# A change to a kernel

A Trainium2 kernel in Tile for eight cores. Each change is traced through the code before it is run; then its result is given, and at the end why.

## The inputs

From the reference program:

~~~python
D_MODEL = 1024
BATCH = 1
SEQ = 256
DEPTH = 2
N_A_LAYERS = DEPTH // 2
N_B_LAYERS = DEPTH - N_A_LAYERS
POOL_WINDOWS = (2, 4, 8, 16)
N_POOL_GROUPS = len(POOL_WINDOWS)
POOL_GROUP = D_MODEL // N_POOL_GROUPS
HEAD_DIM = 64
N_HEADS = D_MODEL // HEAD_DIM
MOBA_BLOCK = 256
MOBA_TOPK = 3
Q_BLOCK = 128
NUM_BUCKETS = 32
MAX_DISTANCE = 128
D_FF = -(-8 * D_MODEL // (3 * 256)) * 256
EPS = 1e-6
kernel_name = 'yoco_pool_moba_hybrid'
_drawn_inputs = setup_float32
def setup_float32(seed: int = 0) -> dict:
    key = jax.random.key(0)
    ks = jax.random.split(key, 14)
    f32 = jnp.float32
    nrm = lambda k, shape: jax.random.normal(k, shape, f32)
    x = nrm(ks[0], (BATCH, SEQ, D_MODEL))
    norm_mixer = 1.0 + 0.05 * nrm(ks[1], (DEPTH, D_MODEL))
    norm_ffn = 1.0 + 0.05 * nrm(ks[2], (DEPTH, D_MODEL))
    pool_w = nrm(ks[3], (N_A_LAYERS, N_POOL_GROUPS, POOL_GROUP, POOL_GROUP)) * POOL_GROUP ** -0.5
    pool_scale = 1.0 + 0.05 * nrm(ks[4], (N_A_LAYERS, D_MODEL))
    kv_norm = 1.0 + 0.05 * nrm(ks[5], (D_MODEL,))
    w_kv = nrm(ks[6], (D_MODEL, 2 * D_MODEL)) * D_MODEL ** -0.5
    w_q = nrm(ks[7], (N_B_LAYERS, D_MODEL, D_MODEL)) * D_MODEL ** -0.5
    w_o = nrm(ks[8], (N_B_LAYERS, D_MODEL, D_MODEL)) * D_MODEL ** -0.5
    rel_bias = 0.5 * nrm(ks[9], (NUM_BUCKETS, N_HEADS))
    w_gate_up = nrm(ks[10], (DEPTH, D_MODEL, 2 * D_FF)) * D_MODEL ** -0.5
    w_down = nrm(ks[11], (DEPTH, D_FF, D_MODEL)) * D_FF ** -0.5
    final_norm = 1.0 + 0.05 * nrm(ks[12], (D_MODEL,))
    return {'x': x, 'norm_mixer': norm_mixer, 'norm_ffn': norm_ffn, 'pool_w': pool_w,
            'pool_scale': pool_scale, 'kv_norm': kv_norm, 'w_kv': w_kv, 'w_q': w_q, 'w_o': w_o,
            'rel_bias': rel_bias, 'w_gate_up': w_gate_up, 'w_down': w_down, 'final_norm': final_norm}
def setup_float32(seed=0):
    import zlib
    import numpy as np
    out = dict(_drawn_inputs(seed))
    spreads = {}
    factors = {'kv_norm': 5.049}
    for name, (base, spread) in spreads.items():
        noise = np.random.default_rng([zlib.crc32(name.encode()), seed]).standard_normal(out[name].shape)
        drawn = base * np.exp(spread * noise) if base else spread * noise
        out[name] = __import__('jax').numpy.asarray(drawn.astype(out[name].dtype))
    for name, factor in factors.items():
        out[name] = (out[name] * factor).astype(out[name].dtype)
    return out
def setup_inputs():
    return {k: jnp.asarray(v).astype(jnp.bfloat16) for k, v in setup_float32(0).items()}
~~~

## The kernel

This version passes the check below. Lines that stand in the diff are not repeated here, as marked.

~~~python
import numpy as np
import concourse.bass as bass
from concourse import mybir
A8 = ("core_a", "core_b", "hbm")
BF = mybir.dt.bfloat16
F32 = mybir.dt.float32
# ... lines 7 to 12 stand in the diff
FS = 352
EPS = 1e-6
NEG = -30000.0
FT = [(0, 128), (128, 128), (256, 96)]
WINS = (2, 4, 8, 16)
def input_shard_spec():
    return {
        "w_q": (None, None, A8),
        "w_o": (None, None, A8),
        "w_down": (None, A8, None),
        "rel_bias": (None, A8),
    }
def _consts():
    B = np.zeros((T, 4, T), np.float32)
    for g, w in enumerate(WINS):
        for t in range(T):
            s0 = max(t + 1 - w, 0)
            B[s0:t + 1, g, t] = 1.0 / (t + 1 - s0)
            B[t, g, t] -= 1.0
# ... lines 32 to 43 stand in the diff
    nf = np.maximum(n, 16).astype(np.float32)
    large = 16 + (np.log(nf / np.float32(16)).astype(np.float32) / np.float32(np.log(8.0)) * np.float32(16)).astype(np.int32)
    large = np.minimum(large, 31)
    bucket = np.where(n < 16, n, large)
    oh = np.zeros((33, 384), np.float32)
    for m in range(383):
        d = 255 - m
        if d >= 0:
            oh[bucket[d], m] = 1.0
        else:
            oh[32, m] = 1.0
    return cb, pair, oh
def kernel(tc, ins, outs):
    nc = tc.nc
    import ml_dtypes
    cb_np, pair_np, oh_np = _consts()
    cb_d = nc.inline_tensor(cb_np.astype(ml_dtypes.bfloat16), name="c_main")
    oh_d = nc.inline_tensor(oh_np.astype(ml_dtypes.bfloat16), name="c_oh")
    pair_d = nc.inline_tensor(pair_np, name="c_pair")
    scr = nc.dram_tensor("skew_scr", [128, 2, 384], BF)
# ... lines 64 to 383 stand in the diff
~~~

## The check

Each version is built for the chip and then run in the instruction-level simulator with its race detector on. The run must end, and the outputs must be finite and agree with the reference within bounds. A version can fail by a data race, a semaphore race, a deadlock, NaN or inf, wrong values, a read of memory that it has not written, or a refusal by the build. The simulator fills memory that was never written with NaN and refuses most reads of bytes that still belong to an earlier tile. Tile gives a tile its slot at its first write; tiles of one tag take their slots in the order in which the code first writes them, while other ready work may be reordered; a deadlock over slots is found when the kernel is built.

## Change 1, to the kernel above

~~~diff
--- before.py
+++ after.py
@@ -7,6 +7,7 @@
 ACT = mybir.ActivationFunctionType
 ALU = mybir.AluOpType
 AX = mybir.AxisListType
+ET = mybir.EngineType
 D = 1024
 T = 256
 FF = 2816
@@ -32,12 +33,10 @@
     b0 = B[0:128, :, 0:144].reshape(128, 576)
     b1 = B[128:256, :, 128:256].reshape(128, 512)
     ident = np.eye(128, dtype=np.float32)
-    sel = np.zeros((128, 2, 32), np.float32)
+    sel = np.zeros((128, 32), np.float32)
     for p in range(128):
-        a = p % 16
-        for b in range(2):
-            sel[p, b, 2 * a + b] = 1.0
-    cb = np.concatenate([ident, b0, b1, sel.reshape(128, 64)], axis=1)
+        sel[p, 2 * (p % 16)] = 1.0
+    cb = np.concatenate([ident, b0, b1, sel], axis=1)
     i = np.arange(128)
     pair = (i[:, None] % 32 == i[None, :] % 32).astype(np.float32)
     n = np.arange(T)
@@ -64,320 +63,361 @@
     out = outs[0]
     x_d = ins["x"][0]
     G8 = [list(range(8))]
-    with tc.sbuf_pool(name="sb", bufs=1) as sb, tc.sbuf_pool(name="wk", bufs=3) as wk, \
-            tc.psum_pool(name="ps", bufs=8) as psp:
+    V, S, PE, POOL = nc.vector, nc.scalar, nc.tensor, nc.gpsimd
+    with tc.sbuf_pool(name="sb", bufs=1) as sb:
         def st(shape, dt, name):
             return sb.tile(shape, dt, name=name)
-        def ps(shape=None, dt=F32):
-            return psp.tile(shape or [128, 512], dt, name="ps", tag="ps")
-        a2a0 = st([128, 8, T], BF, "a2a0")
-        xg1 = st([128, 8, T], BF, "xg1")
-        og = st([128, 8, T], BF, "og")
-        xg2 = st([128, 8, T], BF, "xg2")
-        a2a1 = st([128, 2, D], BF, "a2a1")
-        fin = st([128, 8, T], BF, "fin")
-        with tc.collective(replica_groups=G8, sems=6,
-                           shared_outs=[a2a0[:], xg1[:], og[:], xg2[:], a2a1[:], fin[:]]) as cc:
+        a2a0 = [st([128, 8, 128], BF, f"a2a0{s}") for s in range(2)]
+        xg1 = [st([128, 8, 128], BF, f"xg1{s}") for s in range(2)]
+        og = [st([128, 8, 128], BF, f"og{s}") for s in range(2)]
+        xg2 = [st([128, 8, 128], BF, f"xg2{s}") for s in range(2)]
+        a2a1 = [st([128, D], BF, f"a2a1{s}") for s in range(2)]
+        fin = [st([64, 8, T], BF, f"fin{s}") for s in range(2)]
+        bufs = a2a0 + xg1 + og + xg2 + a2a1 + fin
+        with tc.collective(replica_groups=G8, sems=12, shared_outs=[t[:] for t in bufs]) as cc:
             sem = cc.sems
             def exch(k, dst, src, **kw):
                 inc = cc.remote_dma_broadcast_einops(dst, src, remote_sem=sem[k], **kw)
                 cc.wait_inc(sem[k], inc, acquire=[dst])
-            x = st([128, 2, D], BF, "x")
-            for b in range(2):
-                nc.sync.dma_start(out=x[:, b, :], in_=x_d[b * 128:(b + 1) * 128, :])
-            cb = st([128, 1280], BF, "cb")
-            nc.scalar.dma_start(out=cb[:], in_=cb_d[:, :])
-            ident = cb[:, 0:128]
-            bm0 = cb[:, 128:704]
-            bm1 = cb[:, 704:1216]
-            sel = cb[:, 1216:1280].rearrange("p (b j) -> p b j", b=2)
-            vr = st([48, 128], BF, "vr")
-            nc.scalar.dma_start(out=vr[0:16, :], in_=ins["norm_mixer"].rearrange("l (k p) -> (l k) p", p=128))
-            nc.scalar.dma_start(out=vr[16:32, :], in_=ins["norm_ffn"].rearrange("l (k p) -> (l k) p", p=128))
-            nc.scalar.dma_start(out=vr[32:40, :], in_=ins["kv_norm"].rearrange("(k p) -> k p", p=128))
-            nc.scalar.dma_start(out=vr[40:48, :], in_=ins["pool_scale"].rearrange("l (k p) -> (l k) p", p=128))
-            pw = st([128, 4, 2, 256], BF, "pw")
-            nc.sync.dma_start(out=pw[:], in_=ins["pool_w"][0].rearrange("g (k p) e -> p g k e", p=128))
-            pid = nc.sync.partition_id()
-            wgu = [st([128, 8, 2 * FS], BF, f"wgu{l}") for l in range(2)]
-            wd = [st([128, 3, D], BF, f"wd{l}") for l in range(2)]
-            def load_ffn(l):
-                v = ins["w_gate_up"][l].rearrange("(k p) f -> p k f", p=128)
-                nc.sync.dma_start(out=wgu[l][:, :, 0:FS], in_=v[:, :, bass.ds(pid * FS, FS)])
-                nc.sync.dma_start(out=wgu[l][:, :, FS:2 * FS], in_=v[:, :, bass.ds(pid * FS + FF, FS)])
-                nc.sync.dma_start(out=wd[l][:, 0:2, :], in_=ins["w_down"][l][0:256, :].rearrange("(k p) d -> p k d", p=128))
-                nc.sync.dma_start(out=wd[l][0:96, 2, :], in_=ins["w_down"][l][256:352, :])
-            load_ffn(0)
-            wkv = st([128, 8, 2, 128], BF, "wkv")
-            kvv = ins["w_kv"].rearrange("(k p) f -> p k f", p=128)
-            nc.sync.dma_start(out=wkv[:, :, 0, :], in_=kvv[:, :, bass.ds(pid * 128, 128)])
-            nc.sync.dma_start(out=wkv[:, :, 1, :], in_=kvv[:, :, bass.ds(pid * 128 + D, 128)])
-            wq = st([128, 8, 128], BF, "wq")
-            nc.sync.dma_start(out=wq[:], in_=ins["w_q"][0].rearrange("(k p) f -> p k f", p=128))
-            wo = st([128, 8, 128], BF, "wo")
-            nc.sync.dma_start(out=wo[:], in_=ins["w_o"][0].rearrange("(k p) f -> p k f", p=128))
-            oh = st([33, 384], BF, "oh")
-            nc.sync.dma_start(out=oh[:], in_=oh_d[:, :])
-            rel = st([32, 2], BF, "rel")
-            nc.sync.dma_start(out=rel[:], in_=ins["rel_bias"][:, :])
-            pair = st([128, 128], F32, "pair")
-            nc.sync.dma_start(out=pair[:], in_=pair_d[:, :])
-            gfin = st([128, 256], BF, "gfin")
+            with tc.manual_schedule(engines={ET.PE, ET.Activation, ET.DVE, ET.Pool, ET.SP}):
+                body(tc, nc, ins, out, x_d, cb_d, oh_d, pair_d, scr, st, exch,
+                     a2a0, xg1, og, xg2, a2a1, fin)
+def body(tc, nc, ins, out, x_d, cb_d, oh_d, pair_d, scr, st, exch, a2a0, xg1, og, xg2, a2a1, fin):
+    V, S, PE, POOL = nc.vector, nc.scalar, nc.tensor, nc.gpsimd
+    x = [st([128, D], BF, f"x{s}") for s in range(2)]
+    cb = st([128, 1248], BF, "cb")
+    vr = st([40, 128], BF, "vr")
+    scr_row = st([1, D], BF, "scr_row")
+    pw = st([128, 4, 2, 256], BF, "pw")
+    nc.sync.dma_start(out=x[0][:], in_=x_d[0:128, :])
+    S.dma_start(out=cb[:], in_=cb_d[:, :])
+    nc.sync.dma_start(out=vr[0:16, :], in_=ins["norm_mixer"].rearrange("l (k p) -> (l k) p", p=128))
+    S.dma_start(out=scr_row[:], in_=ins["pool_scale"][:, :])
+    nc.sync.dma_start(out=pw[:], in_=ins["pool_w"][0].rearrange("g (k p) e -> p g k e", p=128))
+    nc.sync.dma_start(out=x[1][:], in_=x_d[128:256, :])
+    S.dma_start(out=vr[16:32, :], in_=ins["norm_ffn"].rearrange("l (k p) -> (l k) p", p=128))
+    S.dma_start(out=vr[32:40, :], in_=ins["kv_norm"].rearrange("(k p) -> k p", p=128))
+    pid = nc.sync.partition_id()
+    wgu = [st([128, 8, 2 * FS], BF, f"wgu{l}") for l in range(2)]
+    wd = [st([128, 3, D], BF, f"wd{l}") for l in range(2)]
+    def load_gu(l):
+        v = ins["w_gate_up"][l].rearrange("(k p) f -> p k f", p=128)
+        for j in range(2):
+            nc.sync.dma_start(out=wgu[l][:, :, FS * j:FS * j + FS], in_=v[:, :, bass.ds(pid * FS + FF * j, FS)])
+    def load_d(l):
+        nc.sync.dma_start(out=wd[l][:, 0:2, :], in_=ins["w_down"][l][0:256, :].rearrange("(k p) d -> p k d", p=128))
+        nc.sync.dma_start(out=wd[l][0:96, 2, :], in_=ins["w_down"][l][256:352, :])
+    load_gu(0)
+    load_d(0)
+    wqkv = st([128, 8, 384], BF, "wqkv")
+    kvv = ins["w_kv"].rearrange("(k p) f -> p k f", p=128)
+    nc.sync.dma_start(out=wqkv[:, :, 0:128], in_=ins["w_q"][0].rearrange("(k p) f -> p k f", p=128))
+    nc.sync.dma_start(out=wqkv[:, :, 128:256], in_=kvv[:, :, bass.ds(pid * 128, 128)])
+    nc.sync.dma_start(out=wqkv[:, :, 256:384], in_=kvv[:, :, bass.ds(pid * 128 + D, 128)])
+    oh = st([33, 384], BF, "oh")
+    nc.sync.dma_start(out=oh[:], in_=oh_d[:, :])
+    rel = st([32, 2], BF, "rel")
+    nc.sync.dma_start(out=rel[:], in_=ins["rel_bias"][:, :])
+    ident = cb[:, 0:128]
+    bm0 = cb[:, 128:704]
+    bm1 = cb[:, 704:1216]
+    sel = cb[:, 1216:1248]
+    ones = st([128, 128], BF, "ones")
+    V.memset(ones[:], 1.0)
+    mhalf = st([128, 2], F32, "mhalf")
+    V.memset(mhalf[:], -0.5)
+    dummy = st([128, 2], F32, "dummy")
+    V.memset(dummy[:], 1.0)
+    S.activation(dummy[:, 1:2], dummy[:, 0:1], ACT.Exp)
+    xs = [st([128, 8, 32], BF, f"xs{s}") for s in range(2)]
+    for s in range(2):
+        V.memset(xs[s][:], 0.0)
+    relb = st([33, 2, 128], BF, "relb")
+    V.memset(relb[:], NEG)
+    pidv = V.partition_id()
+    ms = st([128, 16], F32, "ms")
+    rr = st([128, 16], F32, "rr")
+    ss = st([128, 16], F32, "ss")
+    ncol = [0]
+    def rstd(src, mul):
+        i = ncol[0]
+        ncol[0] += 1
+        V.tensor_scalar(ms[:, i:i + 1], src, mul / D, mul * EPS, ALU.mult, ALU.add)
+        POOL.tensor_tensor(rr[:, i:i + 1], ms[:, i:i + 1], mhalf[:, 0:1], ALU.pow)
+        return rr[:, i:i + 1]
+    sq = [st([128, 8, 128], BF, f"sq{s}") for s in range(2)]
+    x1g = [st([128, 8, 128], BF, f"x1g{s}") for s in range(2)]
+    x1own = [st([128, 128], F32, f"x1own{s}") for s in range(2)]
+    with tc.psum_pool(name="pd", bufs=2) as pdp, tc.psum_pool(name="p0", bufs=4) as p0:
+        vps = p0.tile([128, 40], BF, name="p0", tag="p0")
+        PE.transpose(vps[:], vr[:], ident[0:40, 0:40])
+        gc = st([128, 40], F32, "gc")
+        V.tensor_copy(gc[:], vps[:])
+        gm0, gm1, gf0, gf1, gkv = [gc[:, 8 * i:8 * i + 8] for i in range(5)]
+        scb = pdp.tile([128, 4, 256], F32, name="pd", tag="pd")
+        for h in range(2):
+            PE.matmul(scb[:, 2 * h:2 * h + 2, :].rearrange("p a b -> p (a b)"), ones[0:1, :], scr_row[:, 512 * h:512 * h + 512], start=True, stop=True)
+        junk = [st([128, D], BF, f"junk{s}") for s in range(2)]
+        bs0 = st([128, 4, 144], BF, "bs0")
+        bs1 = st([128, 4, 128], BF, "bs1")
+        dT = [st([128, 8, 128], BF, f"dT{s}") for s in range(2)]
+        def evac2(dst, src0, src1):
+            S.copy(dst[:, 0:4, :], src0)
+            V.tensor_copy(dst[:, 4:8, :], src1)
+        S.activation(junk[0][:], x[0][:], ACT.Square, accum_out=ss[:, 0:1])
+        r0 = rstd(ss[:, 0:1], 1.0)
+        V.tensor_scalar(bs0[:].rearrange("p a b -> p (a b)"), bm0, r0, None, ALU.mult)
+        dp = [p0.tile([128, 4, 128], F32, name="p0", tag="p0") for _ in range(2)]
+        for k in range(8):
+            PE.matmul(dp[k // 4][:, k % 4, :], x[0][:, 128 * k:128 * k + 128], bs0[:, k // 2, 0:128], start=True, stop=True)
+        S.copy(dT[0][:, 0:4, :], dp[0][:])
+        S.copy(dT[0][:, 4:8, :], dp[1][:])
+        for g in range(4):
+            for kc in range(2):
+                k = 2 * g + kc
+                V.scalar_tensor_tensor(pw[:, g, kc, :], pw[:, g, kc, :], gm0[:, k:k + 1], scb[:, g, :], ALU.mult, ALU.mult)
+        S.activation(junk[1][:], x[1][:], ACT.Square, accum_out=ss[:, 1:2])
+        r1 = rstd(ss[:, 1:2], 1.0)
+        V.tensor_scalar(bs1[:].rearrange("p a b -> p (a b)"), bm1, r1, None, ALU.mult)
+        def x1_stage(s):
+            xp = pdp.tile([128, 8, 128], F32, name="pd", tag="pd")
             for g in range(4):
-                nc.sync.dma_start(out=gfin[32 * g:32 * g + 32, :],
-                                  in_=ins["final_norm"][256 * g:256 * g + 256].unsqueeze(0).to_broadcast([32, 256]))
-            load_ffn(1)
-            ones = st([128, 128], BF, "ones")
-            nc.vector.memset(ones[:], 1.0)
-            one1 = st([1, 1], F32, "one1")
-            nc.vector.memset(one1[:], 1.0)
-            epsc = st([128, 1], F32, "epsc")
-            nc.vector.memset(epsc[:], EPS)
-            dummy = st([128, 2], F32, "dummy")
-            nc.vector.memset(dummy[:], 1.0)
-            def table(func):
-                nc.scalar.activation(dummy[:, 1:2], dummy[:, 0:1], func)
-            table(ACT.Sqrt)
-            vps = ps([128, 48], BF)
-            nc.tensor.transpose(vps[:], vr[:], ident[0:48, 0:48])
-            gc = st([128, 48], F32, "gc")
-            nc.vector.tensor_copy(gc[:], vps[:])
-            gm0, gm1, gf0, gf1, gkv, psc = [gc[:, 8 * i:8 * i + 8] for i in range(6)]
-            ss0 = st([128, 2], F32, "ss0")
-            junk0 = st([128, D], BF, "junk0")
-            junk1 = st([128, D], BF, "junk1")
-            nc.scalar.activation(junk0[:], x[:, 0, :], ACT.Square, accum_out=ss0[:, 0:1])
-            nc.vector.scalar_tensor_tensor(junk1[:], x[:, 1, :], 1.0, x[:, 1, :], ALU.mult, ALU.mult, accum_out=ss0[:, 1:2])
-            r0 = st([128, 2], F32, "r0")
-            nc.scalar.activation(r0[:], ss0[:], ACT.Sqrt, scale=1.0 / D, bias=epsc[:])
-            nc.vector.reciprocal(r0[:], r0[:])
-            bs0 = st([128, 4, 144], BF, "bs0")
-            bs1 = st([128, 4, 128], BF, "bs1")
-            nc.vector.tensor_scalar(bs0[:].rearrange("p a b -> p (a b)"), bm0, r0[:, 0:1], None, ALU.mult)
-            nc.vector.tensor_scalar(bs1[:].rearrange("p a b -> p (a b)"), bm1, r0[:, 1:2], None, ALU.mult)
-            xT = st([128, 8, T], BF, "xT")
-            for h in range(2):
-                xp = ps([128, 4, T], BF)
-                for kk in range(4):
-                    k = 4 * h + kk
-                    for b in range(2):
-                        nc.tensor.transpose(xp[:, kk, 128 * b:128 * b + 128], x[:, b, 128 * k:128 * k + 128], ident)
-                nc.scalar.copy(xT[:, 4 * h:4 * h + 4, :], xp[:])
-            dT = st([128, 8, T], BF, "dT")
-            for g in range(4):
-                dp = ps([128, 2, T])
-                for j in range(2):
-                    k = 2 * g + j
-                    nc.tensor.matmul(dp[:, j, 0:144], x[:, 0, 128 * k:128 * k + 128], bs0[:, g, :], start=True, stop=False)
-                    nc.tensor.matmul(dp[:, j, 128:144], x[:, 1, 128 * k:128 * k + 128], bs1[:, g, 0:16], start=False, stop=True)
-                    nc.tensor.matmul(dp[:, j, 144:256], x[:, 1, 128 * k:128 * k + 128], bs1[:, g, 16:128], start=True, stop=True)
-                    if j == 0:
-                        nc.scalar.mul(dT[:, k, :], dp[:, j, :], gm0[:, k:k + 1])
-                    else:
-                        nc.vector.tensor_scalar(dT[:, k, :], dp[:, j, :], gm0[:, k:k + 1], None, ALU.mult)
-            x1 = st([128, 8, T], BF, "x1")
-            x1g = st([128, 8, T], BF, "x1g")
-            sq = [st([128, 8, T], BF, f"sq{i}") for i in range(3)]
-            for g in range(4):
-                yp = ps([128, 2, T])
                 for j in range(2):
                     e = 2 * g + j
+                    PE.matmul(xp[:, e, :], x[s][:, 128 * e:128 * e + 128], ident, start=True, stop=False)
                     for kc in range(2):
-                        nc.tensor.matmul(yp[:, j, :], pw[:, g, kc, 128 * j:128 * j + 128], dT[:, 2 * g + kc, :], start=kc == 0, stop=kc == 1)
-                    nc.vector.scalar_tensor_tensor(x1[:, e, :], yp[:, j, :], psc[:, e:e + 1], xT[:, e, :], ALU.mult, ALU.add)
-                    nc.vector.tensor_scalar(x1g[:, e, :], x1[:, e, :], gf0[:, e:e + 1], None, ALU.mult)
-                    nc.scalar.activation(sq[0][:, e, :], x1[:, e, :], ACT.Square)
-            pidv = nc.vector.partition_id()
-            x1own = st([128, T], F32, "x1own")
-            nc.vector.tensor_copy(x1own[:], x1[:, bass.ds(pidv, 1), :].rearrange("p a t -> p (a t)"))
-            def rms_b(i, src, squares):
-                if squares:
-                    for k in range(8):
-                        if k % 2 == 0:
-                            nc.scalar.activation(sq[i][:, k, :], src[:, k, :], ACT.Square)
+                        PE.matmul(xp[:, e, :], pw[:, g, kc, 128 * j:128 * j + 128], dT[s][:, 2 * g + kc, :], start=False, stop=kc == 1)
+                if g % 2 == 1:
+                    for e in range(2 * g - 2, 2 * g + 2):
+                        if e % 2 == 0:
+                            S.mul(x1g[s][:, e, :], xp[:, e, :], gf0[:, e:e + 1])
                         else:
-                            nc.vector.tensor_tensor(sq[i][:, k, :], src[:, k, :], src[:, k, :], ALU.mult)
-                sp = ps([128, T])
-                for k in range(8):
-                    nc.tensor.matmul(sp[:], ones[:], sq[i][:, k, :], start=k == 0, stop=k == 7)
-                rb = st([128, T], F32, f"rb{i}")
-                nc.scalar.activation(rb[:], sp[:], ACT.Sqrt, scale=1.0 / D, bias=epsc[:])
-                nc.vector.reciprocal(rb[:], rb[:])
-                return rb
-            def r_cols(i, rb, inter=False):
-                rp = ps([128, 2])
-                for b in range(2):
-                    nc.tensor.matmul(rp[:, b:b + 1], rb[0:1, b::2] if inter else rb[0:1, 128 * b:128 * b + 128], one1[:], start=True, stop=True)
-                rc = st([128, 2], F32, f"rc{i}")
-                nc.vector.tensor_copy(rc[:], rp[:])
-                return rc
-            def gate_up(l, xin, rb, fold_r):
-                hT = st([128, 3, T], BF, f"hT{l}")
-                tmps = []
+                            V.tensor_scalar(x1g[s][:, e, :], xp[:, e, :], gf0[:, e:e + 1], None, ALU.mult)
+                    S.activation(sq[s][:, 2 * g - 2:2 * g + 2, :], xp[:, 2 * g - 2:2 * g + 2, :], ACT.Square)
+            V.tensor_copy(x1own[s][:], xp[:, bass.ds(pidv, 1), :].rearrange("p a t -> p (a t)"))
+        x1_stage(0)
+        dp = [p0.tile([128, 4, 128], F32, name="p0", tag="p0") for _ in range(2)]
+        for k in range(8):
+            PE.matmul(dp[k // 4][:, k % 4, :], x[1][:, 128 * k:128 * k + 128], bs1[:, k // 2, :], start=True, stop=False)
+            PE.matmul(dp[k // 4][:, k % 4, 0:16], x[0][:, 128 * k:128 * k + 128], bs0[:, k // 2, 128:144], start=False, stop=True)
+        evac2(dT[1], dp[0][:], dp[1][:])
+        x1_stage(1)
+    with tc.psum_pool(name="ps", bufs=8, reuse_waits="tile") as psp:
+        def ps(shape=None, dt=F32):
+            return psp.tile(shape or [128, 512], dt, name="ps", tag="ps")
+        def ss_mm(s):
+            sp = ps([128, 1])
+            for k in range(8):
+                PE.matmul(sp[:], sq[s][:, k, :], ones[:, 0:1], start=k == 0, stop=k == 7)
+            return sp
+        def gu_mm(l, xin, half):
+            p = ps([128, FS])
+            for k in range(8):
+                PE.matmul(p[:], xin[:, k, :], wgu[l][:, k, FS * half:FS * half + FS], start=k == 0, stop=k == 7)
+            return p
+        tm = [st([128, FS], F32, f"tm{s}") for s in range(2)]
+        th = [st([128, FS], F32, f"th{s}") for s in range(2)]
+        hh = [st([128, FS], BF, f"hh{s}") for s in range(2)]
+        hT = [st([128, 3, 128], BF, f"hT{s}") for s in range(2)]
+        cr = st([128, 4], F32, "cr")
+        def rstd_ffn(i, sp):
+            rh = rstd(sp[:], 4.0)
+            V.tensor_scalar(cr[:, i:i + 1], rh, rh, 2.0, ALU.mult, ALU.mult)
+            return rh, cr[:, i:i + 1]
+        def act1(s, G, rh):
+            S.activation(th[s][:], G[:], ACT.Tanh, scale=rh)
+            V.scalar_tensor_tensor(tm[s][:], th[s][:], 1.0, G[:], ALU.add, ALU.mult)
+        def act2(s, U, c):
+            V.scalar_tensor_tensor(hh[s][:], U[:], c, tm[s][:], ALU.mult, ALU.mult)
+        def h_tr(s):
+            hp = ps([128, 3, 128], BF)
+            for i, (f0, fs) in enumerate(FT):
+                PE.transpose(hp[0:fs, i, :], hh[s][:, f0:f0 + fs], ident)
+            S.copy(hT[s][:, 0:2, :], hp[:, 0:2, :])
+            S.copy(hT[s][0:96, 2, :], hp[0:96, 2, :])
+        y = [[st([128, D], BF, f"y{l}{s}") for s in range(2)] for l in range(2)]
+        def down(l, s):
+            for c in range(2):
+                yp = ps()
                 for i, (f0, fs) in enumerate(FT):
-                    gp = ps([128, T])
-                    for k in range(8):
-                        nc.tensor.matmul(gp[0:fs, :], wgu[l][:, k, f0:f0 + fs], xin[:, k, :], start=k == 0, stop=k == 7)
-                    gr = wk.tile([128, T], F32, name="gr")
-                    th = wk.tile([128, T], F32, name="th")
-                    nc.vector.tensor_tensor(gr[0:fs, :], gp[0:fs, :], rb[0:fs, :], ALU.mult)
-                    nc.scalar.activation(th[0:fs, :], gr[0:fs, :], ACT.Tanh, scale=0.5)
-                    tm = wk.tile([128, T], F32, name="tm")
-                    nc.vector.scalar_tensor_tensor(tm[0:fs, :], th[0:fs, :], 1.0, gr[0:fs, :], ALU.add, ALU.mult)
-                    if fold_r:
-                        nc.vector.scalar_tensor_tensor(tm[0:fs, :], tm[0:fs, :], 0.5, rb[0:fs, :], ALU.mult, ALU.mult)
-                    tmps.append(tm)
-                for i, (f0, fs) in enumerate(FT):
-                    up = ps([128, T])
-                    for k in range(8):
-                        nc.tensor.matmul(up[0:fs, :], wgu[l][:, k, FS + f0:FS + f0 + fs], xin[:, k, :], start=k == 0, stop=k == 7)
-                    nc.vector.tensor_tensor(hT[0:fs, i, :], up[0:fs, :], tmps[i][0:fs, :], ALU.mult)
-                return hT
-            rb0 = rms_b(0, x1, False)
-            table(ACT.Tanh)
-            hT = gate_up(0, x1g, rb0, True)
-            y0 = st([128, 8, T], BF, "y0")
-            for g in range(4):
-                yp = ps([128, 2, T])
-                for j in range(2):
-                    for i, (f0, fs) in enumerate(FT):
-                        nc.tensor.matmul(yp[:, j, :], wd[0][0:fs, i, 128 * (2 * g + j):128 * (2 * g + j) + 128], hT[0:fs, i, :], start=i == 0, stop=i == 2)
-                if g % 2 == 0:
-                    nc.scalar.copy(y0[:, 2 * g:2 * g + 2, :], yp[:])
+                    PE.matmul(yp[:], hT[s][0:fs, i, :], wd[l][0:fs, i, 512 * c:512 * c + 512], start=i == 0, stop=i == 2)
+                if c == 0:
+                    S.copy(y[l][s][:, 0:512], yp[:])
                 else:
-                    nc.vector.tensor_copy(y0[:, 2 * g:2 * g + 2, :], yp[:])
-            exch(0, a2a0[:], y0[:], rearrange="R p S f -> S p R f")
-            table(ACT.Sqrt)
+                    V.tensor_copy(y[l][s][:, 512:1024], yp[:])
+        spA = ss_mm(0)
+        gA = gu_mm(0, x1g[0], 0)
+        rhA, cA = rstd_ffn(0, spA)
+        act1(0, gA, rhA)
+        spB = ss_mm(1)
+        gB = gu_mm(0, x1g[1], 0)
+        rhB, cB = rstd_ffn(1, spB)
+        uA = gu_mm(0, x1g[0], 1)
+        act2(0, uA, cA)
+        act1(1, gB, rhB)
+        uB = gu_mm(0, x1g[1], 1)
+        h_tr(0)
+        act2(1, uB, cB)
+        down(0, 0)
+        exch(0, a2a0[0][:], y[0][0][:].rearrange("p (S f) -> p S f", S=8), rearrange="R p S f -> S p R f")
+        h_tr(1)
+        down(0, 1)
+        exch(1, a2a0[1][:], y[0][1][:].rearrange("p (S f) -> p S f", S=8), rearrange="R p S f -> S p R f")
+        V.tensor_copy(relb[0:32, :, :], rel[:].unsqueeze(2).to_broadcast([32, 2, 128]))
+        ub = st([128, 2, 384], BF, "ub")
+        for h in range(2):
+            bp = ps([128, 384])
+            PE.matmul(bp[:], relb[:, h, :], oh[:], start=True, stop=True)
+            S.copy(ub[:, h, :], bp[:])
+        nc.sync.dma_start(out=scr[:, :, :], in_=ub[:])
+        bias = st([128, 2, 384], BF, "bias")
+        flat = scr[:, :, :]
+        for t in range(2):
+            c = 255 - 128 * t
+            w = 128 + 128 * t
+            src = bass.AP(tensor=flat.tensor, offset=flat.offset + c, ap=[[767, 128], [384, 2], [1, w]])
+            nc.sync.dma_start(out=bias[:, :, 128 * t:128 * t + w], in_=src)
+        for k in range(8):
+            V.tensor_scalar(wqkv[:, k, 0:128], wqkv[:, k, 0:128], gm1[:, k:k + 1], 0.125, ALU.mult, ALU.mult)
+            V.tensor_scalar(wqkv[:, k, 128:384], wqkv[:, k, 128:384], gkv[:, k:k + 1], None, ALU.mult)
+        wo = st([128, 8, 128], BF, "wo")
+        nc.sync.dma_start(out=wo[:], in_=ins["w_o"][0].rearrange("(k p) f -> p k f", p=128))
+        x2own = [st([128, 128], F32, f"x2own{s}") for s in range(2)]
+        x2b = [st([128, 128], BF, f"x2b{s}") for s in range(2)]
+        for s in range(2):
+            sp = ps([128, 128])
+            for r in range(8):
+                PE.matmul(sp[:], a2a0[s][:, r, :], ident, start=r == 0, stop=r == 7)
+            V.tensor_tensor(x2b[s][:], sp[:], x1own[s][:], ALU.add)
+            exch(2 + s, xg1[s][:], x2b[s][:], repeat="R p f -> S p R f")
+            V.tensor_tensor(x2own[s][:], sp[:], x1own[s][:], ALU.add)
+        load_gu(1)
+        load_d(1)
+        pair = st([128, 128], F32, "pair")
+        nc.sync.dma_start(out=pair[:], in_=pair_d[:, :])
+        gfin = st([128, 256], BF, "gfin")
+        for g in range(4):
+            nc.sync.dma_start(out=gfin[32 * g:32 * g + 32, :],
+                              in_=ins["final_norm"][256 * g:256 * g + 256].unsqueeze(0).to_broadcast([32, 256]))
+        def squares(s, src):
+            V.tensor_tensor(sq[s][:, 0:5, :], src[:, 0:5, :], src[:, 0:5, :], ALU.mult)
+            S.activation(sq[s][:, 5:8, :], src[:, 5:8, :], ACT.Square)
+        qk = [st([128, 256], BF, f"qk{s}") for s in range(2)]
+        vv = [st([128, 128], BF, f"vv{s}") for s in range(2)]
+        qkT = [st([128, 2, 128], BF, f"qkT{s}") for s in range(2)]
+        P = [st([128, 2, 128 + 128 * s], BF, f"P{s}") for s in range(2)]
+        PT = [st([128, 2, 1 + s, 128], BF, f"PT{s}") for s in range(2)]
+        nm = st([128, 4], F32, "nm")
+        sm = st([128, 4], F32, "sm")
+        ri = st([128, 4], F32, "ri")
+        oT = [st([128, 128], BF, f"oT{s}") for s in range(2)]
+        sc = [None, None]
+        def qkv_mm(s):
+            p = ps([128, 384])
             for k in range(8):
-                nc.vector.tensor_scalar(wq[:, k, :], wq[:, k, :], gm1[:, k:k + 1], 0.125, ALU.mult, ALU.mult)
-                nc.vector.tensor_scalar(wkv[:, k, :, :], wkv[:, k, :, :], gkv[:, k:k + 1], None, ALU.mult)
-            relb = st([33, 2, 128], BF, "relb")
-            nc.vector.memset(relb[:], NEG)
-            nc.vector.tensor_copy(relb[0:32, :, :], rel[:].unsqueeze(2).to_broadcast([32, 2, 128]))
-            ub = st([128, 2, 384], BF, "ub")
+                PE.matmul(p[:], xg1[s][:, k, :], wqkv[:, k, :], start=k == 0, stop=k == 7)
+            return p
+        def bias_mm(s):
+            w = 128 + 128 * s
+            sc[s] = ps([128, 2, w])
             for h in range(2):
-                bp = ps([128, 384])
-                nc.tensor.matmul(bp[:], relb[:, h, :], oh[:], start=True, stop=True)
-                nc.scalar.copy(ub[:, h, :], bp[:])
-            nc.sync.dma_start(out=scr[:, :, :], in_=ub[:])
-            bias = st([128, 2, 384], BF, "bias")
-            flat = scr[:, :, :]
-            for t in range(2):
-                c = 255 - 128 * t
-                w = 128 + 128 * t
-                src = bass.AP(tensor=flat.tensor, offset=flat.offset + c, ap=[[767, 128], [384, 2], [1, w]])
-                nc.sync.dma_start(out=bias[:, :, 128 * t:128 * t + w], in_=src)
-            sp = ps([128, T])
-            for r in range(8):
-                nc.tensor.matmul(sp[:], ident, a2a0[:, r, :], start=r == 0, stop=r == 7)
-            x2own = st([128, T], F32, "x2own")
-            x2b = st([128, T], BF, "x2b")
-            nc.vector.tensor_tensor(x2b[:], sp[:], x1own[:], ALU.add)
-            exch(1, xg1[:], x2b[:], repeat="R p f -> S p R f")
-            nc.vector.tensor_tensor(x2own[:], sp[:], x1own[:], ALU.add)
-            rb1 = rms_b(1, xg1, True)
-            qp = ps([128, T])
-            for k in range(8):
-                nc.tensor.matmul(qp[:], wq[:, k, :], xg1[:, k, :], start=k == 0, stop=k == 7)
-            kp = ps([128, T])
-            for k in range(8):
-                nc.tensor.matmul(kp[:], wkv[:, k, 0, :], xg1[:, k, :], start=k == 0, stop=k == 7)
-            vp = ps([128, 2, 128])
-            for b in range(2):
-                for k in range(8):
-                    nc.tensor.matmul(vp[:, b, :], xg1[:, k, 128 * b:128 * b + 128], wkv[:, k, 1, :], start=k == 0, stop=k == 7)
-            table(ACT.Exp)
-            rc1 = r_cols(1, rb1)
-            qT = st([128, T], BF, "qT")
-            kT = st([128, T], BF, "kT")
-            nc.vector.tensor_tensor(qT[:], qp[:], rb1[:], ALU.mult)
-            nc.vector.tensor_tensor(kT[:], kp[:], rb1[:], ALU.mult)
-            v = st([128, 2, 128], BF, "v")
-            for b in range(2):
-                nc.scalar.mul(v[:, b, :], vp[:, b, :], rc1[:, b:b + 1])
-            nm = st([128, 4], F32, "nm")
-            sm = st([128, 4], F32, "sm")
-            op = ps([128, T])
-            pTs = []
+                PE.matmul(sc[s][:, h, :], ident, bias[:, h, 128 * s:128 * s + w], start=h == 0, stop=False, skip_group_check=True)
+        def qk_out(s, p, r):
+            V.tensor_scalar(qk[s][:], p[:, 0:256], r, None, ALU.mult)
+            S.mul(vv[s][:], p[:, 256:384], r)
+            tp = ps([128, 2, 128], BF)
+            for j in range(2):
+                PE.transpose(tp[:, j, :], qk[s][:, 128 * j:128 * j + 128], ident)
+            V.tensor_copy(qkT[s][:], tp[:])
+        def scores(s):
             for h in range(2):
                 hp = slice(64 * h, 64 * h + 64)
-                s = ps([128, 384])
-                nc.tensor.matmul(s[:], ident, bias[:, h, :], start=True, stop=False)
-                nc.tensor.matmul(s[:, 0:128], qT[hp, 0:128], kT[hp, 0:128], start=False, stop=False)
-                nc.tensor.matmul(s[:, 128:384], qT[hp, 128:256], kT[hp, :], start=False, stop=True)
-                P = st([128, 384], BF, f"P{h}")
-                for t in range(2):
-                    c = slice(128 * t, 128 + 256 * t)
-                    i = 2 * h + t
-                    nc.vector.tensor_reduce(nm[:, i:i + 1], s[:, c], AX.X, ALU.max, negate=True)
-                    nc.scalar.activation(P[:, c], s[:, c], ACT.Exp, bias=nm[:, i:i + 1], accum_out=sm[:, i:i + 1])
-                    nc.vector.reciprocal(sm[:, i:i + 1], sm[:, i:i + 1])
-                    nc.vector.tensor_scalar(P[:, c], P[:, c], sm[:, i:i + 1], None, ALU.mult)
-                pt = ps([128, 384], BF)
-                for j in range(3):
-                    nc.tensor.transpose(pt[:, 128 * j:128 * j + 128], P[:, 128 * j:128 * j + 128], ident)
-                pT = st([128, 384], BF, f"pT{h}")
+                for b in range(s + 1):
+                    PE.matmul(sc[s][:, h, 128 * b:128 * b + 128], qkT[s][hp, 0, :], qkT[b][hp, 1, :], start=False, stop=b == s, skip_group_check=True)
+            V.tensor_reduce(nm[:, 2 * s:2 * s + 2], sc[s][:], AX.X, ALU.max, negate=True)
+            for h in range(2):
+                i = 2 * s + h
+                S.activation(P[s][:, h, :], sc[s][:, h, :], ACT.Exp, bias=nm[:, i:i + 1], accum_out=sm[:, i:i + 1])
+                V.reciprocal(ri[:, i:i + 1], sm[:, i:i + 1])
+                V.tensor_scalar(P[s][:, h, :], P[s][:, h, :], ri[:, i:i + 1], None, ALU.mult)
+        def pv(s):
+            tp = ps([128, 2, 1 + s, 128], BF)
+            for h in range(2):
+                for b in range(s + 1):
+                    PE.transpose(tp[:, h, b, :], P[s][:, h, 128 * b:128 * b + 128], ident)
                 if h == 0:
-                    nc.scalar.copy(pT[:], pt[:])
+                    S.copy(PT[s][:, h], tp[:, h])
                 else:
-                    nc.vector.tensor_copy(pT[:], pt[:])
-                pTs.append(pT)
+                    V.tensor_copy(PT[s][:, h], tp[:, h])
+            op = ps([128, 128])
             for h in range(2):
                 hp = slice(64 * h, 64 * h + 64)
-                nc.tensor.matmul(op[hp, :], v[:, 0, hp], pTs[h][:, 0:256], start=True, stop=False)
-                nc.tensor.matmul(op[hp, 128:256], v[:, 1, hp], pTs[h][:, 256:384], start=False, stop=True)
-            oT = st([128, T], BF, "oT")
-            nc.vector.tensor_copy(oT[:], op[:])
-            exch(2, og[:], oT[:], repeat="R p f -> S p R f")
-            table(ACT.Sqrt)
+                for b in range(s + 1):
+                    PE.matmul(op[hp, :], vv[b][:, hp], PT[s][:, h, b, :], start=b == 0, stop=b == s)
+            V.tensor_copy(oT[s][:], op[:])
+            exch(4 + s, og[s][:], oT[s][:], repeat="R p f -> S p R f")
+        bias_mm(0)
+        bias_mm(1)
+        squares(0, xg1[0])
+        pA = qkv_mm(0)
+        sA = ss_mm(0)
+        rA = rstd(sA[:], 1.0)
+        qk_out(0, pA, rA)
+        squares(1, xg1[1])
+        pB = qkv_mm(1)
+        sB = ss_mm(1)
+        scores(0)
+        rB = rstd(sB[:], 1.0)
+        qk_out(1, pB, rB)
+        pv(0)
+        scores(1)
+        pv(1)
+        x3b = [st([128, 128], BF, f"x3b{s}") for s in range(2)]
+        for s in range(2):
+            wp = ps([128, 128])
             for k in range(8):
-                nc.vector.tensor_scalar(wgu[1][:, k, :], wgu[1][:, k, :], gf1[:, k:k + 1], None, ALU.mult)
-            wp = ps([128, T])
-            for k in range(8):
-                nc.tensor.matmul(wp[:], wo[:, k, :], og[:, k, :], start=k == 0, stop=k == 7)
-            x3b = st([128, T], BF, "x3b")
-            nc.vector.tensor_tensor(x3b[:], wp[:], x2own[:], ALU.add)
-            exch(3, xg2[:], x3b[:], repeat="R p f -> S p R f")
-            rb2 = rms_b(2, xg2, True)
-            table(ACT.Tanh)
-            rc2 = r_cols(2, rb2, True)
-            hT = gate_up(1, xg2, rb2, False)
-            xs = st([128, 8, 32], BF, "xs")
-            nc.vector.tensor_copy(xs[:], xg2[:, :, bass.ds(pidv * 32, 32)])
-            rh = st([128, 2], F32, "rh")
-            nc.vector.tensor_scalar(rh[:], rc2[:], 0.5, None, ALU.mult)
-            y1 = st([128, 2, D], BF, "y1")
-            for b in range(2):
-                for c in range(2):
-                    yp = ps([128, 512])
-                    for i, (f0, fs) in enumerate(FT):
-                        nc.tensor.matmul(yp[:], hT[0:fs, i, b::2], wd[1][0:fs, i, 512 * c:512 * c + 512], start=i == 0, stop=i == 2)
-                    if c == 0:
-                        nc.scalar.mul(y1[:, b, 512 * c:512 * c + 512], yp[:], rh[:, b:b + 1])
-                    else:
-                        nc.vector.tensor_scalar(y1[:, b, 512 * c:512 * c + 512], yp[:], rh[:, b:b + 1], None, ALU.mult)
-            exch(4, a2a1[:], y1[:], rearrange="R (S a) b c -> S (R a) b c")
-            table(ACT.Sqrt)
-            F = ps([128, T])
+                PE.matmul(wp[:], wo[:, k, :], og[s][:, k, :], start=k == 0, stop=k == 7)
+            V.tensor_tensor(x3b[s][:], wp[:], x2own[s][:], ALU.add)
+            exch(6 + s, xg2[s][:], x3b[s][:], repeat="R p f -> S p R f")
+        for k in range(8):
+            V.tensor_scalar(wgu[1][:, k, :], wgu[1][:, k, :], gf1[:, k:k + 1], None, ALU.mult)
+        squares(0, xg2[0])
+        gA = gu_mm(1, xg2[0], 0)
+        spA = ss_mm(0)
+        rhA, cA = rstd_ffn(2, spA)
+        act1(0, gA, rhA)
+        uA = gu_mm(1, xg2[0], 1)
+        squares(1, xg2[1])
+        act2(0, uA, cA)
+        gB = gu_mm(1, xg2[1], 0)
+        spB = ss_mm(1)
+        rhB, cB = rstd_ffn(3, spB)
+        h_tr(0)
+        act1(1, gB, rhB)
+        down(1, 0)
+        exch(8, a2a1[0][:], y[1][0][:], rearrange="R (S a) c -> S (R a) c")
+        uB = gu_mm(1, xg2[1], 1)
+        act2(1, uB, cB)
+        h_tr(1)
+        down(1, 1)
+        exch(9, a2a1[1][:], y[1][1][:], rearrange="R (S a) c -> S (R a) c")
+        res = [st([128, 256], BF, f"res{s}") for s in range(2)]
+        for s in range(2):
+            V.tensor_copy(xs[s][:, :, 0:32:2], xg2[s][:, :, bass.ds(pidv * 16, 16)])
+            Fp = ps([128, 256])
             for g in range(4):
                 q = slice(32 * g, 32 * g + 32)
                 for j in range(2):
-                    nc.tensor.matmul(F[q, 128 * j:128 * j + 128], xs[:, 2 * g + j, :], ident, start=j == 0, stop=False, tile_position=(0, 32 * g), skip_group_check=True)
+                    PE.matmul(Fp[q, 128 * j:128 * j + 128], xs[s][:, 2 * g + j, :], ident, start=j == 0, stop=False, tile_position=(0, 32 * g), skip_group_check=True)
             for g in range(4):
                 q = slice(32 * g, 32 * g + 32)
-                for b in range(2):
-                    nc.tensor.matmul(F[q, :], sel[:, b, :], a2a1[:, b, 256 * g:256 * g + 256], start=False, stop=b == 1, tile_position=(0, 32 * g), skip_group_check=True)
-            ssf = st([128, 1], F32, "ssf")
-            junkf = st([128, T], BF, "junkf")
-            nc.scalar.activation(junkf[:], F[:], ACT.Square, accum_out=ssf[:])
+                PE.matmul(Fp[q, :], sel, a2a1[s][:, 256 * g:256 * g + 256], start=False, stop=True, tile_position=(0, 32 * g), skip_group_check=True)
+            S.activation(junk[s][:, 0:256], Fp[:], ACT.Square, accum_out=ss[:, 4 + s:5 + s])
             tp = ps([128, 1])
-            nc.tensor.matmul(tp[:], pair[:], ssf[:], start=True, stop=True)
-            rf = st([128, 1], F32, "rf")
-            nc.scalar.activation(rf[:], tp[:], ACT.Sqrt, scale=1.0 / D, bias=epsc[:])
-            nc.vector.reciprocal(rf[:], rf[:])
-            res = st([128, T], BF, "res")
-            nc.vector.scalar_tensor_tensor(res[:], F[:], rf[:], gfin[:], ALU.mult, ALU.mult)
-            exch(5, fin[:], res[:], repeat="R p f -> S p R f")
-            ov = out[0].rearrange("(S j) (g c) -> g j S c", j=32, g=4)
+            PE.matmul(tp[:], pair[:], ss[:, 4 + s:5 + s], start=True, stop=True)
+            rf = rstd(tp[:], 1.0)
+            V.scalar_tensor_tensor(res[s][:], Fp[:], rf, gfin[:], ALU.mult, ALU.mult)
+            exch(10 + s, fin[s][:], res[s][0::2, :], repeat="R p f -> S p R f")
+            ov = out[0, 128 * s:128 * s + 128, :].rearrange("(S j) (g c) -> g j S c", j=16, g=4)
             for g in range(4):
-                nc.sync.dma_start(out=ov[g], in_=fin[32 * g:32 * g + 32, :, :])
+                nc.sync.dma_start(out=ov[g], in_=fin[s][16 * g:16 * g + 16, :, :])
~~~

### Trace

1. The diff in order.
 - Header: `ET` added. `_consts`: `sel` becomes [128, 32], `cb` becomes 1248 columns.
 - Buffers: all exchange buffers split per token half `s`; `sems=12`; `tc.manual_schedule` over five engines.
 - Loads: `vr` [40, 128], `scr_row`, `wqkv` [128, 8, 384], per-half `x`.
 - Norms: Sqrt replaced by `rstd` (DVE, then Pool `ALU.pow`).
 - PSUM: `pd` (2 slots), `p0` (4), then `ps` (8, `reuse_waits="tile"`).
 - FFN is token-major. Attention is per half, with both heads in one tile `sc[s]`. The final reduction uses 16 tokens per core and half, and `res[s][0::2, :]` is sent.

2. Constants. 128 + 576 + 512 + 32 = 1248, and `sel = cb[:, 1216:1248]` ends there. `vr` rows 0:16, 16:32 and 32:40 give five groups of 8 in `gc`. All 40 rows are loaded before `PE.transpose(vps[:], vr[:], ident[0:40, 0:40])`. Closed.

3. First PSUM pools. A `pd` tile is 4 × 256 × 4 = 4096 bytes, two banks; two slots take four. `p0` takes four more, which makes 8. `p0` order is vps, dp, dp, dp, dp: the fifth needs one slot back, and vps was read by `V.tensor_copy(gc[:], vps[:])`. The second `xp` needs the slot of `scb`, whose readers, the `pw` scalings, are written before it. Closed.

4. Pool mix, half 1. For k=0: `x[1]` with `bs1` starts 128 columns, then `x[0]` with `bs0[:, 0, 128:144]` adds to columns 0:16. k=1 starts at columns 128:256 and clears the bank's bits, but group 0 has had its last addition. k=7 is the same in `dp[1]`. Does the shorter stopping matmul matter? The removed code stopped 144 columns with a 16-column matmul in the same way. The sums are those of B at tokens 128 to 143.

5. `x1_stage`: `xp[:, e, :]` starts with the transpose by `ident` and adds two matmuls. The weight is `pw` times `gm0` (input channel 2g+kc) times `scb[:, g, :]` (output channel). This equals the removed form. Banks hold e=0..3 and 4..7. ScalarE and VectorE both read a bank, but the dependencies are still drawn by Tile, which serialises two engines in a bank. Closed.

6. `rstd`. With mul=1: (ss/D + eps)^-0.5 = r. With mul=4: r/2, and `cr` = 2·(r/2)² = r²/2. Then tanh(rG/2)+1, times G, times U, times r²/2 is silu(rG)·rU. Columns used are 2+2+2+2+2 = 10 of 16. Pool touches only `rr`, `ms`, `mhalf`, all SBUF. Whether Pool's `tensor_tensor` takes `ALU.pow` is something the Trainium skill does not say; the operand types are legal. It stays a small risk.

7. FFN shapes. `gu_mm` gives [128, 352] fp32, 1408 bytes, in one bank. `h_tr` writes 96 partitions of slice 2 and `down` reads `hT[s][0:fs, i, :]` with fs=96. No unwritten row is read.

8. Exchanges. Semaphores 0 to 11 are each used once, each with its own destination. a2a0[p, R, f] holds y_R[token p, my f]; `a2a0[s][:, r, :]` as stationary against `ident` gives channel × token, matching `x1own`. Each core sends k before it waits for k, in one common order, so no cycle arises.

9. `ps` slots in attention. `sc[0]` and `sc[1]` stay live; then pA, sA, tp, pB, sB, tp fill eight. `pv(0)` takes two more. In strict rotation its `op` would want the slot of `sc[1]`, read only by later `scores(1)`. Would that deadlock? Slots come from a free pool, and pA, sA and the first tp have all their readers written before `pv(0)`. That closes the deadlock on what is printed.

10. Bits in `sc[s]`. For s=1 the tile is 2 × 256 × 4 = 2048 bytes, exactly one bank; for s=0 it is 1024 bytes, also one bank. `start=h==0`: head 0 clears the bank and writes; head 1 meets clear bits and overwrites; the score matmuls add. The values are right. Bias index: m = c − p + j, so 255 − m = 128t + p − j, and the largest m is 382. Right.

11. Which rows of the PE array do the score matmuls use? `hp = slice(64 * h, 64 * h + 64)` and `PE.matmul(sc[s][:, h, 128 * b:128 * b + 128], qkT[s][hp, 0, :], qkT[b][hp, 1, :], ...)`. Head 0 contracts over partitions 0 to 63 (row tile 0), head 1 over 64 to 127 (row tile 64). Both write all 128 partitions of the one bank of `sc[s]`. For `scores(0)` the trips are h=0,b=0 and, directly behind, h=1,b=0. For `scores(1)` they are h=0,b=0; h=0,b=1; h=1,b=0; h=1,b=1, the row tile changing between the second and third.

12. Does anything order the two? The Trainium skill's PSUM page states that different row tiles may not access one bank at the same time, that software must synchronise them, and that 4 or more fp32 columns raise the collision error. Here each writes 128 columns. Two TensorE instructions get only queue order from Tile, and its bank safety excepts writes from different row tiles. No instruction stands between the heads: `V.tensor_reduce(nm...)` comes after the loop. TensorE start order does not prevent overlap, since matmuls on distinct row groups run concurrently. The removed code had `s = ps([128, 384])` inside the head loop, a bank per head, so this exposure is new. `skip_group_check=True` concerns groups, not this.

13. Other row tiles. The `op[hp, :]` matmuls contract over 128 tokens and differ only in columns; the `Fp[q, ...]` matmuls likewise use `(0, 32 * g)`. Different column tiles may share a bank. K=1, K=33 and K=96 matmuls all start at row 0. Only `scores` has the hazard.

14. End of the kernel. `a2a1[s]` is [(R 16), 1024]; `sel` sends row (R, a) to 2a. `xs` holds tokens at even columns and zeros from the memset at odd ones. Odd rows of `Fp` are 0, their rstd is 1000, and the product is 0, finite. `res[s][0::2, :]` gives 64 rows 16g+a, matching `fin[s][16 * g:16 * g + 16]`. The partition step of 2 sits in dim 0 of a DMA source, where the partition rule of the DMA page places it.

15. Weighing. Arithmetic, slots and semaphores close. The one fault found is in `scores`: two unordered row tiles writing one bank, first met at `scores(0)`. It follows from the code whatever the data; what is uncertain is whether the detector models row-tile overlap between two TensorE instructions. Pool's `pow` is a lesser risk. The forecast is a PSUM bank conflict reported as a race.

Verdict before the run: it fails with a data race (chance of passing: 42 in 100).

### Result

The version failed with a data race.

~~~text
concourse.bass_interp.WorkerRaceCondition: Worker process crashed during simulation: 1 (exit code 1), 2 (exit code 1), 3 (exit code 1), 4 (exit code 1), 5 (exit code 1), 6 (exit code 1), 7 (exit code 1), 8 (exit code 1)
Worker 1 raised bass_rust.PsumBankConflict: PSUM bank conflict (core 0): PE WRITE(ps_515) and the earlier PE WRITE(ps_515) both use PSUM bank 7, partitions 0-31, and nothing orders them: the earlier instruction is PE instruction #396 and engine PE is only synchronized with PE instructions through #362. PSUM collision: two Tensor Engine matmuls from different row tiles (stationary operands at SBUF partitions 0 and 64, tiling mode 64x128) write the same PSUM bank quadrant (partitions 0-127 and 0-127) without ordering. The PE array runs different row tiles of one tiling mode concurrently; on trn2 [cut]
Prior Instruction I-569 :  PE Matmult out=[dt.float32@ps_515_set:[[256, 128], [1, 128]]] in=[dt.bfloat16@qkT0_504_set+128:[[256, 64], [1, 128]], dt.bfloat16@qkT0_504_set:[[256, 64], [1, 128]]] start_tensor_calc=False stop_tensor_calc=True tile_size=(64, 128) tile_position=(0, 0) ldweights=False  layer=timed_kernel
Current Instruction I-570 :  PE Matmult out=[dt.float32@ps_515_set+128:[[256, 128], [1, 128]]] in=[dt.bfloat16@qkT0_504_set+16512:[[256, 64], [1, 128]], dt.bfloat16@qkT0_504_set+16384:[[256, 64], [1, 128]]] start_tensor_calc=False stop_tensor_calc=True tile_size=(64, 128) tile_position=(64, 0) ldweights=False  update:S[PE_88]+=18 layer=timed_kernel
Prior Instruction Traceback:
File "kernel.py", line 83, in kernel
body(tc, nc, ins, out, x_d, cb_d, oh_d, pair_d, scr, st, exch,
File "kernel.py", line 369, in body
scores(0)
File "kernel.py", line 336, in scores
PE.matmul(sc[s][:, h, 128 * b:128 * b + 128], qkT[s][hp, 0, :], qkT[b][hp, 1, :], start=False, 
~~~

## Trying a fix

Steps 11 and 12 found this fault. I-569 and I-570 are the two head trips of `scores(0)`: `qkT0` at partitions 0 and 64, tiling mode 64x128, both writing `ps_515`, bank 7. The repair must keep both heads on one row tile; `scores(1)` shares the loop.

~~~diff
--- before.py
+++ after.py
@@ -305,5 +305,5 @@
         qk = [st([128, 256], BF, f"qk{s}") for s in range(2)]
         vv = [st([128, 128], BF, f"vv{s}") for s in range(2)]
-        qkT = [st([128, 2, 128], BF, f"qkT{s}") for s in range(2)]
+        qkT = [st([64, 4, 128], BF, f"qkT{s}") for s in range(2)]
         P = [st([128, 2, 128 + 128 * s], BF, f"P{s}") for s in range(2)]
         PT = [st([128, 2, 1 + s, 128], BF, f"PT{s}") for s in range(2)]
@@ -326,13 +326,12 @@
             V.tensor_scalar(qk[s][:], p[:, 0:256], r, None, ALU.mult)
             S.mul(vv[s][:], p[:, 256:384], r)
-            tp = ps([128, 2, 128], BF)
-            for j in range(2):
-                PE.transpose(tp[:, j, :], qk[s][:, 128 * j:128 * j + 128], ident)
+            tp = ps([64, 4, 128], BF)
+            for j in range(4):
+                PE.transpose(tp[:, j, :], qk[s][:, 64 * j:64 * j + 64], ident)
             V.tensor_copy(qkT[s][:], tp[:])
         def scores(s):
             for h in range(2):
-                hp = slice(64 * h, 64 * h + 64)
                 for b in range(s + 1):
-                    PE.matmul(sc[s][:, h, 128 * b:128 * b + 128], qkT[s][hp, 0, :], qkT[b][hp, 1, :], start=False, stop=b == s, skip_group_check=True)
+                    PE.matmul(sc[s][:, h, 128 * b:128 * b + 128], qkT[s][:, h, :], qkT[b][:, 2 + h, :], start=False, stop=b == s, skip_group_check=True)
             V.tensor_reduce(nm[:, 2 * s:2 * s + 2], sc[s][:], AX.X, ALU.max, negate=True)
             for h in range(2):
~~~

Four transposes of 64 columns put q0, q1, k0, k1 on partitions 0 to 63, so every score matmul starts at row 0 and queue order suffices. The transposed tile takes 4 × 128 × 2 = 1024 bytes, one bank, and the number of PSUM tiles is unchanged, so slots stay as they were. The values are the same. The larger risk is a fault in the unexecuted tail, such as the send of `res[s][0::2, :]` with its partition step. Chance of passing: 77 in 100.

The patched version passed the check.

The run confirms that both heads on one row tile satisfy the detector, and that the rest of the kernel passes, the send of `res[s][0::2, :]` included; the patched version was not run on a chip. The patch cures the fault. It gives up the heads' separate row groups in `scores` and issues four transposes per half instead of two. The sentence above that the repair must keep both heads on one row tile is too strict: `bias_mm` could instead take a tile, and so a bank, per head, as the removed code did.

## Why change 1 failed

The rule that decides stands in the Trainium skill's PSUM page: two TensorE writes from different row tiles may not access one bank at the same time, and software must keep them apart. Before the change, a PSUM tile taken inside the head loop protected these writes.

A chip would be harmed: the skill gives error 1004 for such writes of at least 4 fp32 columns, and these write 128.

The trace in hindsight. Steps 11 and 12 decided it.

Step 9 holds. `sc[0]`, `sc[1]`, pA, sA, tp, pB, sB, tp are eight tiles in call order, and `scores(0)` allocates none. In strict rotation over eight slots, the ninth and tenth tiles, `tp` and `op` of `pv(0)`, would take the slots of `sc[0]` and `sc[1]` wherever the rotation began, and `sc[1]` is read only in the later `scores(1)`. The free pool is what removes that deadlock, as the step says. The patched version keeps this count of tiles.

The first result settles step 15's doubt: the detector does model row tiles. The pass of the patched version settles Pool `pow` for the build and simulator; on a chip it is not run.

To carry over. When a change puts the outputs of several matmuls, here those of two heads, into one PSUM bank, check the start partitions of each matmul's operands: slices at 0 and 64 in one tiling mode are different row tiles, and queue order on TensorE does not separate their writes to the same quadrant of that bank.
